# A change to a kernel

A Trainium2 kernel in raw Bass. Each change is traced through the code before it is run; then its result is given, and at the end why.

## The inputs

From the reference program:

~~~python
D_MODEL = 1024
BATCH = 1
SEQ = 256
DEPTH = 2
ATTN_HEADS = 16
HEAD_DIM = 64
ATTN_WIDTH = ATTN_HEADS * HEAD_DIM
IDX_HEADS = 8
IDX_DIM = 64
IDX_SCALE = (IDX_HEADS ** -0.5) * (IDX_DIM ** -0.5)
TOPK_MAX = 256
Q_BLOCK = 128
ROPE_THETA = 10000.0
D_INNER = 2 * D_MODEL
SSM_HEAD_DIM = 64
SSM_HEADS = D_INNER // SSM_HEAD_DIM
SSM_GROUPS = 4
HEADS_PER_GROUP = SSM_HEADS // SSM_GROUPS
D_STATE = 128
SSM_CONV = 4
SSM_CHUNK = 256
XBC_WIDTH = D_INNER + 2 * SSM_GROUPS * D_STATE
D_FF = 2816
FFN_CONV = 3
EPS = 1e-6
SPLITS = (ATTN_WIDTH, ATTN_WIDTH, ATTN_WIDTH, IDX_HEADS * IDX_DIM, IDX_DIM, IDX_HEADS,
          D_INNER, XBC_WIDTH, SSM_HEADS, D_MODEL, D_MODEL)
IN_WIDTH = sum(SPLITS)
SPLIT_POINTS = tuple(int(v) for v in np.cumsum(SPLITS)[:-1])
MLA_HEADS = 8
MLA_NOPE = 64
MLA_ROPE = 32
MLA_QK = MLA_NOPE + MLA_ROPE
MLA_V = 64
MLA_Q_RANK = 384
MLA_KV_RANK = 256
ROPE_BASE = 10000.0
GLA_HEADS = 4
GLA_DK = 64
GLA_DV = 128
GLA_GATE_RANK = 16
GLA_TAU = 16.0
def setup_inputs(seed=0):
    out = dict(first_inputs(seed))
    for name, value in second_inputs(seed + 1).items():
        if name != "x":
            out[name + "_2"] = value
    return out
def setup_inputs(seed=0):
    import zlib
    import numpy as np
    out = dict(_drawn_inputs(seed))
    spreads = {}
    factors = {'q_norm_g': 6.884,
     'k_norm_g': 6.712,
     'ssm_conv_b': 8.0,
     'd_skip': 3.078,
     'ffn_conv_b': 8.0,
     'norm1_g_2': 3.066,
     'mla_q_norm_g_2': 8.0,
     'mla_kv_norm_g_2': 8.0,
     'mla_q_head_g_2': 8.0,
     'mla_k_head_g_2': 8.0,
     'gla_b_gate_2': 3.114,
     'gla_out_g_2': 6.472,
     's5_lam_re_2': 64.0,
     's5_lam_im_2': 24.192,
     's5_b_re_2': 33.864,
     's5_b_im_2': 34.128,
     's5_c_re_2': 34.016,
     's5_c_im_2': 34.672,
     's5_log_dt_2': 25.488,
     's5_b_glu_2': 62.724,
     'gate_b_2': 8.0,
     'norm2_g_2': 4.225}
    for name, (base, spread) in spreads.items():
        noise = np.random.default_rng([zlib.crc32(name.encode()), seed]).standard_normal(out[name].shape)
        drawn = base * np.exp(spread * noise) if base else spread * noise
        out[name] = __import__('jax').numpy.asarray(drawn.astype(out[name].dtype))
    for name, factor in factors.items():
        out[name] = (out[name] * factor).astype(out[name].dtype)
    return out
~~~

## The kernel

This version passes the check below. Parts that the changes do not touch are left out, as marked.

~~~python
from contextlib import ExitStack
import numpy as np
import concourse.bass as bass
from concourse import mybir
F32 = mybir.dt.float32
F32R = mybir.dt.float32r
I32 = mybir.dt.int32
ACT = mybir.ActivationFunctionType
ALU = mybir.AluOpType
T = 256
NEG = -1e30
GONE = -3e38
# ... lines 13 to 25 left out
    at, n = {}, 0
# ... lines 27 to 35 left out
    at, n = {}, 0
    for name, k in CONSTS:
        at[name] = (n, k)
# ... lines 39 to 41 left out
    at, n = const_columns()
# ... lines 43 to 78 left out
class Unit:
    def __init__(self, block, parts, src, mode):
        self.block, self.parts, self.src, self.mode = block, parts, src, mode
        self.nk = block[3]
        self.n = sum(m for _, m in block[4])
        self.first = self.last = False
class Group:
    def __init__(self, kind, l, gi, units):
        self.kind, self.l, self.gi, self.units = kind, l, gi, units
        self.key = (kind, l, gi)
def split_group(kind, l, gi, name, KC, halves, src, cross=False):
    per = sum(m for segs in halves for _, m in segs)
    if KC * per <= SLOT:
        at, parts = 0, []
# ... lines 93 to 96 left out
        return Group(kind, l, gi, [Unit((name, l, 0, KC, tuple(s for g in halves for s in g)), parts, src, "split")])
    units = []
    for k0 in range(0, KC, 8):
        for h, segs in enumerate(halves):
            units.append(Unit((name, l, k0, min(8, KC - k0), tuple(segs)), [(h, 0, sum(m for _, m in segs))], src,
                              "split"))
    return Group(kind, l, gi, units)
def groups_of(kind, l, name, KC, c0, n, src):
    return [split_group(kind, l, gi, name, KC, halves, src) for gi, halves in enumerate(pair_banks(chunks(c0, n)))]
def tokens_group(kind, l, gi, name, parts, width):
    units = []
    for k0, nk, segs in parts:
        m = sum(x for _, x in segs)
        units.append(Unit((name, l, k0, nk, tuple(segs)), [(0, 0, m)], "h", ("tokens", width)))
    return Group(kind, l, gi, units)
def stage_a(l):
# ... lines 113 to 126 left out
    out = groups_of("res", l, "w_out", 8, 0, 8, "m")
    return (iq + ik + dt + xc[:4] + [q[0], k[0]] + xc[4:8] + [q[1], k[1]] + v + xc[8:] + [q[2], k[2], q[3], k[3]]
            + ga + gm + z + ao + so + out)
def stage_b(l):
    up = [split_group("up", l, j, "w_up", 8, [[(128 * j, 128)], [(2816 + 128 * j, 128)]], "h") for j in range(22)]
    return up + groups_of("res", l, "w_down", 22, 0, 8, "f1")
def native_group(kind, l, gi, name, KC, halves, src, mode="native"):
    at, parts = 0, []
# ... lines 135 to 138 left out
    return Group(kind, l, gi, [Unit((name, l, 0, KC, tuple(s for g in halves for s in g)), parts, src, mode)])
def stage_c(l):
# ... lines 141 to 150 left out
    uq = [native_group("q2", l, i, "mla_w_uq_2", 3, g, "cq") for i, g in enumerate(pair_banks(chunks(0, 8, 96)))]
    uk = [native_group("k2", l, i, "mla_w_ukv_2", 2, g, "ckv")
# ... lines 153 to 156 left out
    b = [groups_of("b%d" % i, l, "w_br_%s_2" % nm, 4, 0, 8, src)
         for i, (nm, src) in enumerate((("mla", "mla"), ("gla", "gla"), ("s5", "glu")))]
    glu = groups_of("glu", l, "s5_w_glu_2", 4, 0, 4, "s5")
    out = groups_of("res", l, "w_out_2", 8, 0, 8, "m2")
    return (su + cq + ckv + pe + glr + gq + gk + gv + gr + uq + uk + uv + g[1] + b[1] + g[0] + g[2] + b[0] + glu
            + b[2] + out)
def stage_d(l):
    return groups_of("ff", l, "w_ff1_2", 8, 0, 32, "h") + groups_of("res", l, "w_ff2_2", 32, 0, 8, "f2")
STAGES = [(stage_a, 0), (stage_b, 0), (stage_a, 1), (stage_b, 1), (stage_c, 0), (stage_d, 0), (stage_c, 1),
          (stage_d, 1)]
class Plan:
    def __init__(self):
        self.units, self.groups, self.base, self.stage_of = [], [], [], []
        offset, nsplit, prev = 0, 0, {}
        by_half = {}
        for st, (build, l) in enumerate(STAGES):
            self.base.append(len(self.units))
            for g in build(l):
                g.stage = st
                g.bank = len(self.groups) % 2
                g.before = prev.get(g.bank)
                prev[g.bank] = g
                for x in g.units:
                    x.group, x.stage, x.i = g, st, len(self.units)
# ... lines 181 to 186 left out
                        x.half_before = by_half.get(x.half)
                        by_half[x.half] = x.i
                        nsplit += 1
                    self.units.append(x)
                g.units[0].first = g.units[-1].last = True
# ... lines 192 to 197 stand in the diff
            [g for g in self.groups if g.stage == st][-1].closing = True
        self.closing = [[g for g in self.groups if g.stage == st][-1] for st in range(8)]
        for x in self.units:
            b = self.base[x.stage + 1] - self.base[x.stage]
            x.pool = x.split and STAGES[x.stage][0] is stage_b and x.i - self.base[x.stage] < 44 and x.i % 4 == 3
class Sig:
    def __init__(self, sem):
        self.sem, self.at, self.n, self.counted = sem, {}, 0, False
    def inc(self, *key, by=1):
        self.n += by
        if key:
            assert self.counted == (key in self.at) and (not self.counted or self.at[key] == self.n), key
            self.at[key] = self.n
        return self.sem
# ... lines 212 to 216 left out
    def then_inc(self, *a):
        return self
# ... lines 219 to 225 left out
        self.eng, self.seen = eng, {}
    def wait_ge(self, *events):
        for sem, value in events:
            if self.seen.get(sem.name, 0) < value:
                self.eng.wait_ge(sem, value)
                self.seen[sem.name] = value
class Lane:
    def __init__(self, sig, name, banks, scratch):
        self.b, self.s = banks, scratch
        self.P, self.A, self.V, self.G = (sig(f"{name}_{e}") for e in ("tensor", "scalar", "vector", "gpsimd"))
def turn_ticks(first, n, num, den):
    return [first + (num * i) // den for i in range(n)]
# ... lines 238 to 242 left out
    "ssd": [9, 11, 13] + [17, 19, 21, 23, 25, 27] + [29, 31, 33, 35, 37, 39] + [45, 47, 49, 51, 53, 55]
           + [57, 59, 61, 63, 65, 67] + [69],
    "gate0": [76, 78, 80], "gate1": [80, 82, 84], "gate2": [84, 86, 88], "gate3": [88, 90, 92],
    "cuto": [81, 83],
}
# ... lines 248 to 256 stand in the diff
def program(nc, io):
    plan = Plan()
    units = plan.units
    ctx = ExitStack()
    with ctx:
        def sb(name, shape, dt=F32):
            return ctx.enter_context(nc.sbuf_tensor(name, shape, dt))
        def sem(name):
            return ctx.enter_context(nc.semaphore(name))
        sigs = []
        def sig(name):
            sigs.append(Sig(sem(name)))
            return sigs[-1]
# ... lines 270 to 277 stand in the diff
        cols = sb("cols", [128, NCOL])
        rows = sb("rows", [128, 128])
        trig = sb("trig", [128, 2, T])
        mod = sb("mod", [128, 2, 48])
        nsc = sb("nsc", [128, 16])
        small_at = int(nc.sbuf_base)
        small = sb("small", [128, 1200])
# ... lines 285 to 290 stand in the diff
        FFP = [[nc.alloc_sbuf_tensor_at(f"ff{i}{part}", [128, n, T], F32R, offset=base + 4 * j * n * T)
                for j, part in enumerate("hl")] for i, n in ((1, 22), (2, 32))]
        def over(name, off, n):
            return nc.alloc_sbuf_tensor_at(name, [128, n, T], F32R, offset=base + 4 * off)
        scr = sb("scr", [128, 9, 512])
        bank = [ctx.enter_context(nc.psum_tensor(f"bank{i}", [128, 512], F32)) for i in range(8)]
# ... lines 297 to 313 left out
        def twice(ap):
            return ap.unsqueeze(1).to_broadcast([ap.shape[0], 2, ap.shape[1]])
# ... lines 316 to 321 left out
        OTL, OTH = over("otl", oQ, 8), over("oth", oXD, 8)
        XCL, XCH = over("xcl", oXC, 16), over("xch", oK, 16)
        adabuf, silc = ar(oADA, 1024), ar(oSC, 1024)
        a2, n2 = {}, 0
        for nm, n in (("QH", 2048), ("KH", 2048), ("VV", 1024), ("OA", 1024), ("CQ", 768), ("CKV", 512), ("GQ", 512),
# ... lines 327 to 333 left out
        QH, KH = ar(a2["QH"], 8, T), ar(a2["KH"], 8, T)
# ... lines 335 to 351 left out
        LA, LB = Lane(sig, "lane_a", bank[2:4], [scr[:, 0, :], scr[:, 1, :]]), Lane(
            sig, "lane_b", bank[4:6], [scr[:, 2, :], scr[:, 3, :]])
        LC = Lane(sig, "lane_c", bank[6:8], [scr[:, 4, :], scr[:, 5, :], scr[:, 6, :]])
# ... lines 355 to 362 left out
        ev_scalar, ev_vector = sig("bank_scalar"), sig("bank_vector")
# ... lines 364 to 366 left out
        FREED_BY_VECTOR = {"dt", "xc", "ao", "so", "res", "up", "pe", "b0", "b1", "b2"}
        def bank_free(g):
            return (ev_vector if g.kind in FREED_BY_VECTOR else ev_scalar)(*g.key, g.stage)
# ... lines 370 to 381 left out
        def h_ready(st, c):
            return norm_vector("lo", st, c)
        agenda = {}
        for st, (build, l) in enumerate(STAGES):
            for table, of in ((A_TICKS, stage_a), (C_TICKS, stage_c)):
                if build is of:
                    for name, slots in table.items():
                        for s in slots:
                            agenda.setdefault(plan.base[st] + s, []).append((name, l))
        for l in range(2):
            st = 3 + 2 * l
            for s in S5_TICKS[STAGES[st][0]]:
                agenda.setdefault(plan.base[st] + s, []).append(("s5set", l))
        ada_at = {}
        for n, j in enumerate(range(16, 48)):
            ada_at[plan.base[0] + 1 + 3 * n] = (0, j)
            ada_at[plan.base[2] + 1 + 3 * n] = (1, j)
        for j in range(16):
            ada_at[plan.base[1] + 1 + 4 * j] = (1, j)
        def act_set(x):
            return 6 if x in (ACT.Ln, ACT.Exp, None) else 18 if x in (ACT.Silu, ACT.Tanh, ACT.Sin) else None
        def sync_program(e):
# ... lines 404 to 408 left out
            for x in units:
                if x.i >= NSLOT:
                    p.wait_ge(raw_free(units[x.i - NSLOT]))
                src = io["w"][x.offset:x.offset + 128 * x.nk * x.n].rearrange("(p f) -> p f", p=128)
                e.dma_start(raw(x), src).then_inc(weights_in[x.i % NSLOT].inc(x.i, by=16), 16)
            dst = io["out"].rearrange("p (a b) -> p a b", b=T)
            for gi in range(4):
                p.wait_ge(ev_vector("res", 1, gi, 7))
# ... lines 417 to 419 left out
        def tensor_program(e):
            p = Prog(e)
            def mm(out, pairs, start=True, stop=True):
                for i, (a, b) in enumerate(pairs):
                    ins = e.matmul(out, a, b, start=(start and i == 0), stop=(stop and i == len(pairs) - 1))
                return ins
# ... lines 426 to 434 left out
            def attn(l, L, par):
                kw, c0 = 128 * (par + 1), 128 * par
                p.wait_ge(ev_scalar("iq", l, par, 2 * l))
                mm(L.b[0][:, :], [(con("perm"), flat(IQ[:, 2 * par:2 * par + 2, :]))]).then_inc(L.P.inc("iq", l), 1)
                yield
                if par == 0:
                    p.wait_ge(ev_scalar("ik", l, 0, 2 * l), L.V("iqs", l))
                    mm(L.b[0][:, 0:T], [(con("perm"), IK)]).then_inc(L.P.inc("ik", l), 1)
                yield
                for i in range(4):
                    p.wait_ge(LA.V("iq", l), LB.V("iq", l), LA.V("ik", l))
# ... lines 446 to 463 left out
            def rope_pe(L, l, bi, xq, xk, ones, perm, n):
# ... lines 465 to 467 left out
                mm(L.b[1][0:n, :], [(ones, L.s[1][0:n, :])]).then_inc(L.P.inc("ss", l, bi), 1)
# ... lines 469 to 471 left out
                mm(L.b[1][0:n, :], [(perm, xk)]).then_inc(L.P.inc("turn", l, bi), 1)
# ... lines 473 to 500 left out
            def ssd(l):
# ... lines 502 to 509 left out
                mm(b[0:64, 384:512], [(adt2[:, 64:128], low)], start=False).then_inc(L.P.inc("cs", l), 1)
# ... lines 511 to 520 left out
                for g in range(4):
# ... lines 522 to 528 left out
                    mm(b[:, T:384], [(bm[:, 128:T], cm[:, 128:T])]).then_inc(L.P.inc("cb", l, g), 1)
# ... lines 530 to 554 left out
            def gate(l, g):
# ... lines 556 to 558 left out
                mm(L.b[1][:, 0:T], [(con("ones"), L.s[0][:, T * j:T * j + T]) for j in range(2)]).then_inc(
# ... lines 560 to 562 left out
            def gla(l):
# ... lines 564 to 599 left out
                for h in range(5):
# ... lines 601 to 614 left out
                    if h:
                        p.wait_ge(L.A("osq", l, h - 1))
                        mm(L.b[(h - 1) % 2][:, T:512], [(con("ones"), L.s[(h - 1) % 2][:, 0:T])]).then_inc(
# ... lines 618 to 630 left out
            def heads(l, par):
# ... lines 632 to 637 left out
                for pr, before in ((par, None), (par + 2, par)):
                    yield from pair_pe(L, m, pr, before, par + 2, lambda h: QH[0:96, h, :], lambda h: KH[0:96, h, :],
                                       lambda h, t: VV2[:, t, 64 * h:64 * h + 64],
                                       ev_scalar("v2", l, 1, 4 + 2 * l))
            def s5(l):
                L = LC
                def inputs(q, h):
                    R = slice(32 * ((2 * q + h) % 4), 32 * ((2 * q + h) % 4) + 32)
                    p.wait_ge(ev_scalar("su", l, q // 4, 4 + 2 * l), s5_in(l))
                    for i in range(2):
                        ins = mm(L.b[h][:, i * T:i * T + T],
                                 [(SB5[R, i, 128 * (q // 2):128 * (q // 2) + 128], SU[R, q // 2, :])])
                    ins.then_inc(L.P.inc("in", l, q, h), 1)
                def y(q):
                    p.wait_ge(L.V("states", l, q))
                    for h in range(2):
# ... lines 654 to 656 left out
                        ins = mm(L.b[0][R, 0:T], [(SC5[:, i, 32 * t:32 * t + 32], sa[:, i * T:i * T + T])
# ... lines 658 to 678 left out
            SOURCE = {"h": (HTH, HTL), "m": (HTH, HTL), "m2": (HTH, HTL), "o": (OTH, OTL), "y": (XCH, XCL),
                      "f1": FFP[0], "f2": FFP[1], "mla": (BRH[0], BRL[0]), "gla": (BRH[1], BRL[1]),
                      "s5": (BRH[2], BRL[2]), "glu": (BRH[0], BRL[0])}
            def chunk_ready(x, k):
                l = x.group.l
                if x.src == "h":
                    return h_ready(x.stage, k)
                if x.src == "m":
                    return ev_vector("mixlo", l, k // 2)
                if x.src == "m2":
                    return ev_vector("mergelo", l, k // 2)
                if x.src == "o":
                    return LA.V("olo", l, k // 2)
                if x.src == "y":
                    return (LA, LB)[k // 4 % 2].V("ylo", l, k // 4, k // 2 % 2)
                if x.src == "f1":
                    return ev_vector("fflo", l, k)
                if x.src == "f2":
                    return ev_vector("ff2lo", l, k // 2)
                if x.src == "mla":
                    return LB.V("oalo", l, k // 2)
                if x.src == "gla":
                    return LA.V("oglo", l, k // 2)
                if x.src == "s5":
                    return LC.V("yslo", l, k // 2)
                if x.src == "glu":
                    return ev_vector("glulo", l, k // 2)
                return LB.V(x.src, l)
            def unit(x):
                g = x.group
                b = bank[g.bank]
                if x.split:
                    wh, wl = chunk3(half(WH, x), x), chunk3(half(WL, x), x)
# ... lines 712 to 715 left out
                if x.first and g.before:
                    p.wait_ge(bank_free(g.before))
                if x.mode == "split":
                    hi, lo = SOURCE[x.src]
                    k0, KC = x.block[2], g.units[-1].block[2] + g.units[-1].nk
                    for h, at, m in x.parts:
                        o = b[0:m, h * T:h * T + T]
                        for k in range(x.nk):
                            p.wait_ge(chunk_ready(x, k0 + k))
                            a, z = wh[:, k, at:at + m], wl[:, k, at:at + m]
                            mm(o, [(a, hi[:, k0 + k, :]), (a, lo[:, k0 + k, :])], start=(k0 + k == 0 and (h == 0 or KC <= 8)), stop=False)
                            ins = mm(o, [(z, hi[:, k0 + k, :])], start=False, stop=(k0 + k == KC - 1 and (x.last or KC <= 8)))
                elif x.mode == "native":
                    src = CQ if x.src == "cq" else CKV
                    p.wait_ge(chunk_ready(x, 0))
                    for h, at, m in x.parts:
                        ins = mm(b[0:m, h * T:h * T + T], [(wn[:, k, at:at + m], src[:, k, :]) for k in range(x.nk)])
                elif x.mode == "native tokens":
                    p.wait_ge(chunk_ready(x, 0))
                    for t in range(2):
                        ins = mm(b[:, t * T:t * T + x.n],
                                 [(CKV[:, k, 128 * t:128 * t + 128], wn[:, k, :]) for k in range(x.nk)])
                else:
                    width, k0 = x.mode[1], x.block[2]
                    for t in range(2):
                        tk = slice(128 * t, 128 * t + 128)
                        for k in range(x.nk):
                            p.wait_ge(chunk_ready(x, k0 + k))
                            c = k0 + k
                            pairs = [(HTH[:, c, tk], wh[:, k, :]), (HTL[:, c, tk], wh[:, k, :]),
                                     (HTH[:, c, tk], wl[:, k, :])]
                            ins = mm(b[:, t * width:t * width + x.n], pairs, start=(c + t == 0),
# ... lines 748 to 753 stand in the diff
                        p.wait_ge(bank_free(x.group.before))
                for k in range(8):
                    p.wait_ge(chunk_ready(xs[0], k))
                    for x in xs:
                        h, at, m = x.parts[0]
# ... lines 759 to 767 stand in the diff
            make = {"attn0": lambda l: attn(l, LA, 0), "attn1": lambda l: attn(l, LB, 1), "ssd": ssd,
                    "gate0": lambda l: gate(l, 0), "gate1": lambda l: gate(l, 1), "gate2": lambda l: gate(l, 2),
                    "gate3": lambda l: gate(l, 3), "cuto": lambda l: empty(2), "gla": gla, "norms": norms,
                    "heads0": lambda l: heads(l, 0), "heads1": lambda l: heads(l, 1), "cutm": lambda l: empty(1),
                    "s5": s5, "s5set": lambda l: empty(8)}
            live = {}
            for u in range(len(units) + 1):
                g = plan.ended.get(u - 3)
                if g and g.kind == "res" and g.gi == 2 and g.stage < 7:
                    p.wait_ge(norm_vector("sq", g.stage + 1, 2))
                    sums(5, square_sum, g.stage + 1, start=True)
                if u == len(units):
                    break
                if u in plan.base:
                    boundary(plan.base.index(u))
                for key in agenda.get(u, ()):
# ... lines 784 to 792 stand in the diff
            return scr[:, 5 + c // 2 % 2, T * (c % 2):T * (c % 2) + T]
        square_sum = scr[:, 8, 0:T]
        def urgent(g):
            return (g.kind in ("so", "b2") and g.gi == 3) or g.kind == "glu"
        def residual_ready(st, c):
            l = STAGES[st - 1][1]
            return ev_vector("res", l, c // 2, st - 1) if c % 2 else ev_vector("half", l, c // 2, st - 1)
# ... lines 800 to 802 left out
        def scalar_program(e):
# ... lines 804 to 822 left out
            def hi(x):
# ... lines 824 to 827 left out
            def rsqrt(out, src, n, S, *key, rows_=128):
                act(out, src, ACT.Ln, scale=1.0 / n, bias=con("eps", rows_=rows_)).then_inc(S.inc(), 1)
                p.wait_ge(S.now())
                act(out, out, ACT.Exp, scale=-0.5).then_inc(S.inc(*key), 1)
            def boundary(st):
# ... lines 833 to 846 left out
                for c in range(8):
                    p.wait_ge(norm_vector("t", st, c))
                    if ab:
                        ins = act(HTH[:, c, :], norm_tile(c), ACT.Identity, bias=mod[:, l, 24 * (st % 2) + c:][:, 0:1])
                    else:
                        ins = act(HTH[:, c, :], norm_tile(c), ACT.Copy)
                    ins.then_inc(norm_scalar.inc("hi", st, c), 1)
            def evac(g, s):
                k, l, gi = g.key
                ps, st = bank[g.bank], g.stage
# ... lines 857 to 861 left out
                if s == 0 and k in plain:
                    dst, how = plain[k]
                    if how == "pair":
                        ins = act(dst[:, 2 * gi:2 * gi + 2, :], v2(ps[:, :]), ACT.Copy)
                    else:
                        ins = act(dst[:, :, 256 * gi:256 * gi + 256], v2(ps[:, :]), ACT.Copy)
                    ins.then_inc(ev_scalar.inc(k, l, gi, st), 1)
                elif s == 0 and k == "ik":
                    act(IK, ps[:, 0:T], ACT.Copy).then_inc(ev_scalar.inc(k, l, gi, st), 1)
                elif s == 0 and k == "xc":
                    for h in range(2):
                        c = 2 * gi + h
                        act(XC[:, c, :], ps[:, h * T:h * T + T], ACT.Identity, scale=col("ssm_conv_w", l, 72 + c),
# ... lines 875 to 879 left out
                elif s == 0 and k in ("ga", "gm"):
                    dst = (GA if k == "ga" else GM)[:, 2 * gi:2 * gi + 2, :]
                    act(dst, v2(ps[:, :]), ACT.Tanh, scale=0.5).then_inc(ev_scalar.inc(k, l, gi, st), 1)
                elif s == 0 and k == "z":
                    if gi >= 2:
                        p.wait_ge(ev_vector("z", l, gi - 2))
                    act(scr[:, 7 + gi % 2, :], ps[:, :], ACT.Silu).then_inc(ev_scalar.inc(k, l, gi, st), 1)
                elif s == 1 and k == "so":
                    p.wait_ge(ev_vector("mix", l, gi))
                    c = slice(2 * gi, 2 * gi + 2)
                    act(HTH[:, c, :], GA[:, c, :], ACT.Copy).then_inc(ev_scalar.inc("mixhi", l, gi), 1)
                elif s == 1 and k == "res" and gi < 3 and st < 7:
# ... lines 892 to 917 left out
                elif s == 0 and k == "glr":
                    act(glr, ps[0:16, 0:T], ACT.Copy).then_inc(ev_scalar.inc(k, l, gi, st), 1)
                elif s == 0 and k == "gr":
                    act(GR[:, 2 * gi:2 * gi + 2, :], v2(ps[:, :]), ACT.Silu).then_inc(ev_scalar.inc(k, l, gi, st), 1)
                elif s == 0 and k in ("q2", "k2"):
                    n, off = (96, a2["QH"]) if k == "q2" else (64, a2["KH"])
                    act(ar(off + 512 * gi, 512, p1=n), ps[0:n, :], ACT.Copy).then_inc(ev_scalar.inc(k, l, gi, st), 1)
                elif s == 0 and k in ("g0", "g1", "g2"):
# ... lines 926 to 929 left out
                    if br == 2:
                        p.wait_ge(LA.P("pv", 4 + l, 3), LB.P("pv", 4 + l, 2))
# ... lines 932 to 936 left out
                elif s == 1 and k == "b2":
                    p.wait_ge(ev_vector("merge", l, gi))
                    c = slice(2 * gi, 2 * gi + 2)
                    act(HTH[:, c, :], MG[:, c, :], ACT.Copy).then_inc(ev_scalar.inc("mergehi", l, gi), 1)
# ... lines 941 to 952 left out
                elif s == 0 and k == "ff":
                    if gi >= 5:
                        p.wait_ge(ev_vector("ff2lo", l, gi - 5))
                    act(scr[:, gi % 5, :], ps[:, :], ACT.Relu).then_inc(ev_scalar.inc(k, l, gi, st), 1)
# ... lines 957 to 960 left out
            def rope_act(L, m, bi, xq, xk, n, width, ready):
                p.wait_ge(*ready)
# ... lines 963 to 1049 left out
            def gate(l, g):
                L = (LA, LB)[g % 2]
# ... lines 1052 to 1061 left out
                p.wait_ge(L.V("yn", l, g), LA.P("pv", l, 5), LB.P("pv", l, 7))
# ... lines 1063 to 1066 left out
            def cuto(l):
                for t in range(2):
                    p.wait_ge(LA.A("o", l, 5), LB.A("o", l, 7), LC.P("y", l, 15))
# ... lines 1070 to 1114 left out
            def norms(l):
                L = LB
# ... lines 1117 to 1122 left out
                        ins = act(L.s[1][:, 0:T], X[:, 2, :], ACT.Square)
                    ins.then_inc(L.A.inc(key + "sq", l), 1)
                    yield
                    p.wait_ge(L.P(key, l))
                    rsqrt(L.s[0][:, 0:T], L.b[0][:, 0:T], 128 * n, L.A, key + "rs", l)
                    yield
# ... lines 1129 to 1135 stand in the diff
                for pr in (par, par + 2):
                    yield from pair_act(L, m, pr, OA[:, pr, :], 96 ** -0.5, 16 * par)
            def cutm(l):
                p.wait_ge(LA.A("o", 4 + l, 3), LB.A("o", 4 + l, 2))
                for j in range(2):
                    c = slice(2 * j, 2 * j + 2)
                    act(BRH[0][:, c, :], OA[:, c, :], ACT.Copy).then_inc(LB.A.inc("oahi", l, j), 1)
                yield
            def s5set(l):
                L = LC
# ... lines 1146 to 1159 left out
            def s5(l):
                L = LC
# ... lines 1162 to 1176 left out
                p.wait_ge(L.V("ys", l, 3), L.G("ct", l, 7))
# ... lines 1178 to 1182 left out
            make = {"attn0": lambda l: attn(l, LA, 0), "attn1": lambda l: attn(l, LB, 1), "ssd": ssd,
                    "gate0": lambda l: gate(l, 0), "gate1": lambda l: gate(l, 1), "gate2": lambda l: gate(l, 2),
                    "gate3": lambda l: gate(l, 3), "cuto": cuto, "gla": gla, "norms": norms,
                    "heads0": lambda l: heads(l, 0), "heads1": lambda l: heads(l, 1), "cutm": cutm, "s5": s5,
# ... lines 1187 to 1205 left out
            for u in range(len(units) + 1):
                if u == 0:
                    for x in units[0:3]:
                        hi(x)
                if u < len(units) and u in plan.base:
                    boundary(plan.base.index(u))
                g = plan.ended.get(u - 1)
# ... lines 1213 to 1215 left out
                if u + 3 < len(units) and units[u + 3].split:
                    hi(units[u + 3])
                for s in range(3):
                    g = plan.ended.get(u - 1 - s)
                    if g and not urgent(g) and not (g.kind == "res" and s == 0):
# ... lines 1221 to 1226 left out
        def vector_program(e):
# ... lines 1228 to 1231 left out
            def lo(x):
# ... lines 1233 to 1235 left out
            def residual(g, l):
                st, ps = g.stage, bank[g.bank]
# ... lines 1238 to 1240 left out
                for h in range(2):
                    c = 2 * g.gi + h
                    x, y = XT[:, c, :], ps[:, h * T:h * T + T]
# ... lines 1244 to 1251 left out
                    ins.then_inc(ev_vector.inc("res" if h else "half", l, g.gi, st), 1)
            def boundary(st):
                if st:
                    residual(plan.closing[st - 1], STAGES[st - 1][1])
# ... lines 1256 to 1263 left out
                def low(c):
                    p.wait_ge(norm_scalar("hi", st, c))
                    h = HTH[:, c, :].bitcast(F32)
                    if st < 4:
                        ins = e.scalar_tensor_tensor(HTL[:, c, :], norm_tile(c), mod[:, l, 24 * (st % 2) + c:][:, 0:1],
                                                     h, ALU.add, ALU.subtract)
                    else:
                        ins = e.tensor_tensor(HTL[:, c, :], norm_tile(c), h, ALU.subtract)
                    ins.then_inc(norm_vector.inc("lo", st, c), 1)
# ... lines 1273 to 1287 left out
            def conv(name, ntap, l, cs, outs, ps, ready, g):
                nch = 24 if name == "ssm_conv" else 44
                at = list(ready)
                for d in range(1, ntap):
                    for h in range(2):
                        p.wait_ge(at[h])
                        ins = e.scalar_tensor_tensor(outs[h][:, d:T], ps[:, h * T:h * T + T - d],
                                                     col(name + "_w", l, (ntap - 1 - d) * nch + cs[h]),
                                                     outs[h][:, d:T], ALU.mult, ALU.add)
                        if d == ntap - 1 and h:
                            ins.then_inc(ev_vector.inc(*g.key, g.stage), 1)
# ... lines 1299 to 1301 left out
            def evac(g, s):
                k, l, gi = g.key
                ps, st = bank[g.bank], g.stage
# ... lines 1305 to 1307 left out
                if s == 0 and k == "dt":
                    src = v2(ps[:, 0:128])
                    p.wait_ge(in_rows("in"))
                    e.tensor_copy(v2(small[:, 64:80]), src[:, :, 0:8])
                    e.tensor_tensor(v2(dt), src[:, :, 8:40], twice(rows[:, 32 * l:32 * l + 32]), ALU.add).then_inc(
                        ev_vector.inc(k, l, gi, st), 1)
                elif s == 0 and k == "xc":
                    c = 2 * gi
                    conv("ssm_conv", 4, l, (c, c + 1), (XC[:, c, :], XC[:, c + 1, :]), ps,
                         [ev_scalar("conv", l, gi, 1)] * 2, g)
                elif s == 0 and k == "z":
                    p.wait_ge(ev_scalar(k, l, gi, st), LC.V("y", l, 2 * gi + 1))
                    x = flat(XC[:, c2, :])
                    e.tensor_tensor(x, x, scr[:, 7 + gi % 2, :], ALU.mult).then_inc(ev_vector.inc("z", l, gi), 1)
                elif s == 0 and k == "ao":
                    p.wait_ge(ev_scalar("ga", l, gi, st))
                    d = GA[:, c2, :]
                    e.scalar_tensor_tensor(d, d, 1.0, v2(ps[:, :]), ALU.add, ALU.mult).then_inc(
                        ev_vector.inc(k, l, gi, st), 1)
                elif s == 0 and k == "so":
                    p.wait_ge(ev_scalar("gm", l, gi, st))
                    d, a = GM[:, c2, :], GA[:, c2, :]
                    serial(e.scalar_tensor_tensor(d, d, 1.0, v2(ps[:, :]), ALU.add, ALU.mult), ev_vector, k, l, gi, st)
                    e.tensor_tensor(a, a, d, ALU.add).then_inc(ev_vector.inc("mix", l, gi), 1)
                elif s == 1 and k == "so":
                    p.wait_ge(ev_scalar("mixhi", l, gi))
                    e.tensor_tensor(HTL[:, c2, :], GA[:, c2, :], HTH[:, c2, :].bitcast(F32), ALU.subtract).then_inc(
                        ev_vector.inc("mixlo", l, gi), 1)
                elif s == 0 and k == "res":
                    residual(g, l)
                elif s == 1 and k == "res" and st < 7:
# ... lines 1339 to 1347 left out
                elif k == "up":
                    t = scr[:, gi % 5, :]
                    vv, gg = t[:, 0:T], t[:, T:512]
                    if s == 0:
                        conv("ffn_conv", 3, l, (gi, 22 + gi), (vv, gg), ps,
                             [ev_scalar("conv2", l, gi, 1)] * 2, g)
                    elif s == 1:
                        p.wait_ge(ev_scalar("gated", l, gi))
                        e.tensor_tensor(vv, gg, vv, ALU.mult).then_inc(ev_vector.inc("ff", l, gi), 1)
                    else:
                        p.wait_ge(ev_scalar("ffhi", l, gi))
# ... lines 1359 to 1366 stand in the diff
                        ev_vector.inc(k, l, gi, st), 1)
                elif s == 0 and k in ("b0", "b2"):
                    d, m = (GX if k == "b0" else G2)[:, c2, :], MG[:, c2, :]
                    p.wait_ge(ev_scalar("g" + k[1], l, gi, st))
                    serial(e.scalar_tensor_tensor(d, d, 1.0, v2(ps[:, :]), ALU.add, ALU.mult), ev_vector, k, l, gi, st)
                    e.tensor_tensor(m, m, d, ALU.add).then_inc(
                        ev_vector.inc("merge" if k == "b2" else "merge0", l, gi), 1)
                elif s == 1 and k == "b2":
                    p.wait_ge(ev_scalar("mergehi", l, gi))
                    e.tensor_tensor(HTL[:, c2, :], MG[:, c2, :], HTH[:, c2, :].bitcast(F32), ALU.subtract).then_inc(
                        ev_vector.inc("mergelo", l, gi), 1)
                elif k == "glu":
                    if s == 0:
                        p.wait_ge(ev_scalar(k, l, gi, st), LC.V("ys", l, 3))
# ... lines 1381 to 1410 left out
            def pair_dve(L, m, pr, before, mask, scale, si, ready):
                mx, nb, sm, rc = (small[:, si + 4 * i:si + 4 * i + 4] for i in range(4))
                p.wait_ge(L.P("qk", m, pr), *ready)
# ... lines 1414 to 1434 left out
            def turn(L, x, cosap, sinap, key, l):
# ... lines 1436 to 1438 left out
                e.tensor_tensor(v2(s, n), v2(b, n), sinap.unsqueeze(1).to_broadcast([128, n, T]), ALU.mult).then_inc(
                    L.V.inc(key + "s", l), 1)
                e.tensor_tensor(v2(x, n), v2(x, n), cosap.unsqueeze(1).to_broadcast([128, n, T]), ALU.mult).then_inc(
# ... lines 1442 to 1492 left out
            def ssd(l):
                L = LC
                p.wait_ge(L.A("exp", l))
                e.tensor_scalar(tmq, tmp, 1.0, None, ALU.add).then_inc(L.V.inc("one", l), 1)
# ... lines 1497 to 1507 left out
                e.tensor_tensor(adt2.rearrange("p (t n h) -> p t n h", t=2, n=2),
                                v2(dt).unsqueeze(2).to_broadcast(four),
                                ea.unsqueeze(1).unsqueeze(1).to_broadcast(four), ALU.mult).then_inc(
# ... lines 1511 to 1578 left out
            def gla(l):
# ... lines 1580 to 1600 left out
                p.wait_ge(L.G("zero", l))
# ... lines 1602 to 1671 left out
            def cutm(l):
                for j in range(2):
                    c = slice(2 * j, 2 * j + 2)
                    p.wait_ge(LB.A("oahi", l, j))
                    e.tensor_tensor(BRL[0][:, c, :], OA[:, c, :], BRH[0][:, c, :].bitcast(F32),
                                    ALU.subtract).then_inc(LB.V.inc("oalo", l, j), 1)
# ... lines 1678 to 1755 left out
            def s5(l):
                L = LC
                V, r = L.V, s5c(1)
                sets = [(L.s[0], L.s[1], L.b[0]), (L.s[2], SX, L.b[1])]
                def a(q, h):
# ... lines 1761 to 1763 left out
                    p.wait_ge(L.P("in", l, q, h), L.G("ct", l, q))
# ... lines 1765 to 1768 left out
                    rb = r[:, 2 * q + h:2 * q + h + 1].to_broadcast([128, T])
# ... lines 1770 to 1822 left out
            def ada(l, j, tile, ready):
                p.wait_ge(ready, start_scalar("c"))
# ... lines 1825 to 1837 left out
            make = {"attn0": lambda l: attn(l, LA, 0), "attn1": lambda l: attn(l, LB, 1), "ssd": ssd,
                    "gate0": lambda l: gate(l, 0), "gate1": lambda l: gate(l, 1), "gate2": lambda l: gate(l, 2),
                    "gate3": lambda l: gate(l, 3), "cuto": cuto, "gla": gla, "norms": norms,
                    "heads0": lambda l: heads(l, 0), "heads1": lambda l: heads(l, 1), "cutm": cutm, "s5": s5,
# ... lines 1842 to 1855 left out
            for u in range(len(units) + 1):
                if u == 0:
                    for x in units[0:3]:
                        lo(x)
                if u in plan.base:
                    boundary(plan.base.index(u))
                g = plan.ended.get(u - 1)
# ... lines 1863 to 1869 stand in the diff
                    g = plan.ended.get(u - 1 - s)
                    if g and not urgent(g) and not (g.kind == "res" and g.gi == 3):
                        evac(g, s)
                if u - 2 in ada_at:
                    l, j = ada_at[u - 2]
                    ada(l, j, adabuf, ada_in(l, j))
# ... lines 1876 to 1880 left out
        def gpsimd_program(e):
            p = Prog(e)
            def turns(l, qs):
                tab = [TF[:, i, :].rearrange("p (a b) -> p a b", b=16) for i in range(4)]
                S = LC.G
                p.wait_ge(LC.V("tf", l))
                for q in qs:
                    if q > 1:
                        p.wait_ge(LC.V("states", l, q - 2))
                    for h in range(2):
                        fr, fi, gr, gi = (t[:, 2 * q + h, :] for t in tab)
                        fast = lambda z: z.unsqueeze(1).to_broadcast([128, 16, 16])
                        slow = lambda z: z.unsqueeze(2).to_broadcast([128, 16, 16])
                        for i, (a, b, c, d, op) in enumerate(((gr, fr, gi, fi, ALU.subtract),
                                                              (gr, fi, gi, fr, ALU.add))):
                            o = CT[:, q % 2, i, 256 * h:256 * h + 256].rearrange("p (a b) -> p a b", b=16)
                            summed = S.now()
                            e.tensor_tensor(o, slow(a), fast(b), ALU.mult).then_inc(S.inc(), 1)
                            p.wait_ge(summed)
                            e.tensor_tensor(SG, slow(c), fast(d), ALU.mult).then_inc(S.inc(), 1)
                            p.wait_ge(S.now())
                            last = e.tensor_tensor(o, o, SG, op)
                            if h + i < 2:
                                last.then_inc(S.inc(), 1)
                    last.then_inc(S.inc("ct", l, q), 1)
            before = None
            for u in range(len(units)):
                if u + 3 < len(units) and units[u + 3].pool:
                    x = units[u + 3]
# ... lines 1910 to 1919 left out
                for l in range(2):
                    if u == plan.base[3 + 2 * l] + 36:
                        p.wait_ge(h_ready(3 + 2 * l, 7))
                        e.dma_start(flat(SC5), io["s5"][l, 0]).then_inc(s5_in.inc(by=16), 16)
                        e.dma_start(flat(SB5), io["s5"][l, 1]).then_inc(s5_in.inc(l, by=16), 16)
                        e.dma_start(wgate, io["wgate"][l]).then_inc(wgate_in.inc(l, by=16), 16)
                    if u == plan.base[4 + 2 * l] - 1:
                        turns(l, (0, 1))
                    if u == plan.base[4 + 2 * l]:
# ... lines 1929 to 1935 stand in the diff
        for s in sigs:
            s.n, s.counted = 0, True
        block = ctx.enter_context(nc.Block())
        @block.sync
        def _(eng):
# ... lines 1941 to 1953 left out
    return [x.block for x in units]
# ... lines 1955 to 1965 left out
    at, n = vec_columns()
# ... lines 1967 to 2002 left out
def declare(nc):
    at, n = vec_columns()
    shapes = {"w": [Plan().words], "cols": [128, n], "crow": [1024], "wada": [2, 48, 128, 1024], "cst": [128, const_columns()[1]], "xt": [128, 2048], "pos": [256],
              "rows": [128], "s5": [2, 2, 128, 1024], "wgate": [2, 16, 256]}
    io = {k: nc.dram_tensor("in_" + k, s, I32 if k == "pos" else F32, kind="ExternalInput").ap()
          for k, s in shapes.items()}
    io["out"] = nc.dram_tensor("out_0", [128, 2048], F32, kind="ExternalOutput").ap()
# ... lines 2010 to 2020 left out
~~~

## The check

Each version is built for the chip and then run in the instruction-level simulator with its race detector on. The run must end, and the outputs must be finite and agree with the reference within bounds. A version can fail by a data race, a semaphore race, a deadlock, NaN or inf, wrong values, a read of memory that it has not written, or a refusal by the build. The simulator fills memory that was never written with NaN and refuses most reads of bytes that still belong to an earlier tile.

## Change 1, to the kernel above

~~~diff
--- before.py
+++ after.py
@@ -192,6 +192,8 @@
                 g.end = g.units[-1].i
                 self.groups.append(g)
         self.base.append(len(self.units))
+        self.opens = set(self.base[:8]) | {g.units[0].i for g in self.groups
+                                           if g.kind == "res" and g.gi == 0 and g.stage in (0, 2, 4, 6)}
         self.words = offset
         self.ended = {g.end: g for g in self.groups}
         for st in range(8):
@@ -248,9 +250,9 @@
 C_TICKS = {
     "gla": [12, 16, 17, 18, 19, 21, 22, 23, 24, 25, 26, 27],
     "norms": [8, 9, 10, 11],
-    "heads0": [29, 30, 32, 34, 35, 37, 39, 40, 42, 44, 45, 47, 49, 50],
-    "heads1": [30, 31, 33, 35, 36, 38, 40, 41, 43, 45, 46, 48, 50, 51],
-    "cutm": [53],
+    "heads0": [30, 31, 34, 35, 36, 39, 40, 42, 43, 44, 46, 48, 49, 50],
+    "heads1": [32, 33, 36, 37, 38, 41, 42, 44, 45, 46, 48, 50, 51, 52],
+    "cutm": [55],
     "s5": turn_ticks(6, 32, 8, 5) + [57, 58, 59, 60, 61],
 }
 S5_TICKS = {stage_b: [48, 50, 52, 54, 56, 58, 60, 62], stage_d: [38, 40, 42, 44, 46, 48, 50, 52]}
@@ -270,8 +272,6 @@
         COL, NCOL = vec_columns()
         CON, NCON = const_columns()
         XT = sb("XT", [128, 8, T])
-        HTH = sb("HTH", [128, 8, T], F32R)
-        HTL = sb("HTL", [128, 8, T], F32R)
         WH = sb("WH", [128, NHALF, SLOT], F32R)
         WL = sb("WL", [128, NHALF, SLOT], F32R)
         cst = sb("cst", [128, NCON])
@@ -285,6 +285,8 @@
         csr = nc.alloc_sbuf_tensor_at("csr", [128, T], F32R, offset=small_at + 4 * 400)
         picks = sb("picks", [128, 32], F32R)
         ring = sb("ring", [128, NSLOT, SLOT])
+        HTH = sb("HTH", [128, 8, T], F32R)
+        HTL = sb("HTL", [128, 8, T], F32R)
         base = int(nc.sbuf_base)
         assert base % 32 == 0
         AR = sb("arena", [128, ARENA])
@@ -748,6 +750,7 @@
                                      stop=(c == 7 and t == 1))
                 ins.then_inc(unit_done.inc(x.i), 1)
             def opening(xs):
+                hi, lo = SOURCE[xs[0].src]
                 for x in xs:
                     p.wait_ge(lo_done(x))
                     if x.first and x.group.before:
@@ -759,9 +762,9 @@
                         wh, wl = chunk3(half(WH, x), x), chunk3(half(WL, x), x)
                         o = bank[x.group.bank][0:m, h * T:h * T + T]
                         alone = x is xs[2]
-                        mm(o, [(wh[:, k, :], HTH[:, k, :]), (wh[:, k, :], HTL[:, k, :])], start=(k == 0 and x.first),
+                        mm(o, [(wh[:, k, :], hi[:, k, :]), (wh[:, k, :], lo[:, k, :])], start=(k == 0 and x.first),
                            stop=False)
-                        ins = mm(o, [(wl[:, k, :], HTH[:, k, :])], start=False,
+                        ins = mm(o, [(wl[:, k, :], hi[:, k, :])], start=False,
                                  stop=(k == 7 and (x.last or alone)))
                         if k == 7:
                             ins.then_inc(unit_done.inc(x.i), 1)
@@ -784,9 +787,9 @@
                     if key not in live:
                         live[key] = make[key[0]](key[1])
                     next(live[key])
-                if u in plan.base:
+                if u in plan.opens:
                     opening(units[u:u + 3])
-                elif u - 1 not in plan.base and u - 2 not in plan.base:
+                elif u - 1 not in plan.opens and u - 2 not in plan.opens:
                     unit(units[u])
             assert all(next(s, "end") == "end" for s in live.values())
         def square_tile(c):
@@ -1129,7 +1132,7 @@
             def heads(l, par):
                 L, m, st = (LB, LA)[par], 4 + l, 4 + 2 * l
                 for bi in (par, par + 2):
-                    ready = [ev_scalar("q2", l, bi, st), ev_scalar("k2", l, bi, st), ev_vector("pe", l, 0, st)]
+                    ready = [ev_scalar("q2", l, bi, st), ev_scalar("k2", l, bi, st), LB.G("pe", l)]
                     ready += [L.V("oglo", l, 1) if par else L.V("ckv", l)] if bi == par else [L.V("k", m, par)]
                     yield from rope_act(L, m, bi, ar(a2["QH"] + 512 * bi, 512, p1=96),
                                         ar(a2["KH"] + 512 * bi, 512, p1=96), 96, 96, ready)
@@ -1359,8 +1362,7 @@
                         e.tensor_tensor(FFP[0][1][:, gi, :], vv, FFP[0][0][:, gi, :].bitcast(F32),
                                         ALU.subtract).then_inc(ev_vector.inc("fflo", l, gi), 1)
                 elif s == 0 and k == "pe":
-                    e.tensor_copy(KH[64:96, :, :], ps[64:96, 0:T].unsqueeze(1).to_broadcast([32, 8, T])).then_inc(
-                        ev_vector.inc(k, l, gi, st), 1)
+                    e.tensor_copy(KH[64:96, 0, :], ps[64:96, 0:T]).then_inc(ev_vector.inc(k, l, gi, st), 1)
                 elif s == 0 and k == "b1":
                     p.wait_ge(ev_scalar("g1", l, gi, st), LA.V("og", l, 3))
                     e.scalar_tensor_tensor(MG[:, c2, :], GX[:, c2, :], 1.0, v2(ps[:, :]), ALU.add, ALU.mult).then_inc(
@@ -1863,7 +1865,7 @@
                 if g and urgent(g):
                     evac(g, 0)
                     evac(g, 1)
-                for v in (() if u in plan.base else (u + 2, u + 3) if u + 1 in plan.base else (u + 2,)):
+                for v in (() if u in plan.opens else (u + 2, u + 3) if u + 1 in plan.opens else (u + 2,)):
                     if v < len(units) and units[v].split and not units[v].pool:
                         lo(units[v])
                 for s in range(3):
@@ -1929,7 +1931,12 @@
                         p.wait_ge(h_ready(4 + 2 * l, 7))
                         e.memset(AT.rearrange("p a b c -> p (a b c)"), 0.0).then_inc(LA.G.inc(), 1)
                         e.memset(SF.rearrange("p a b c -> p (a b c)"), 0.0).then_inc(LA.G.inc("zero", l), 1)
-                        turns(l, range(2, 8))
+                        turns(l, range(2, 6))
+                        p.wait_ge(LC.G("ct", l, 5), ev_vector("pe", l, 0, 4 + 2 * l))
+                        e.tensor_copy(KH[64:96, 1:8, :], KH[64:96, 0, :].unsqueeze(1).to_broadcast(
+                            [32, 7, T])).then_inc(LB.G.inc("pe", l), 1)
+                        p.wait_ge(LB.G("pe", l))
+                        turns(l, range(6, 8))
         posi = scr[:, 8, 0:T].bitcast(I32)
         for f in (sync_program, tensor_program, vector_program, scalar_program, gpsimd_program):
             f(Count())
~~~

### Trace

1. The hunks, in order.
 - Plan: new set `opens` = the eight stage bases plus the first unit of `res` group 0 in stages 0, 2, 4, 6.
 - `C_TICKS`: `heads0`, `heads1` and `cutm` move later.
 - HTH and HTL are allocated after `ring` instead of after XT.
 - `opening`: `hi, lo = SOURCE[xs[0].src]` replaces HTH/HTL in its matmuls.
 - The tensor loop tests `plan.opens`.
 - `heads` on Scalar waits for `LB.G("pe", l)` instead of the vector `pe` event.
 - Vector's `pe` evacuation copies only KH[64:96, 0, :].
 - Vector's `lo` schedule tests `plan.opens`.
 - GpSimd: turns 2..5, a copy into KH[64:96, 1:8, :] with an increment and a wait, then turns 6, 7.

2. Which units does the new opening take? `groups_of("res", l, "w_out", 8, 0, 8, "m")` gives four groups of two 128-column halves. The definition of SLOT is left out; `KC * per` is 8 × 256 = 2048. If that exceeds SLOT, as `alone = x is xs[2]` and the two-unit-per-group scheme expect, each group has two units. With O the first unit, the opening takes O and O+1 (group 0) and O+2 (first half of group 1, the other bank). All are split units with `k0` 0 and 8 chunks, which is what `range(8)` needs.

3. PSUM bits. At k=0, unit O has `start` true and clears group 0's bank. O+1 has `x.first` false, so its columns T..2T see clear bits and are overwritten, then accumulate. O+2 starts its own bank. The trio's stops fall at k=7 of O+1 and O+2; O never stops separately but its group does. Unit O+3 runs by `unit` with h=1 and start true because KC is 8. That clears bits over finished columns 0..T of group 1, but the data stay, as the Trainium skill's PSUM page says only bits are cleared. No later matmul adds there. This closes.

4. Can the opening wait for something behind itself? It waits `bank_free(x.group.before)` for so2 and so3 (or b2 groups 2 and 3). Those events come from Vector: `urgent(g)` evacuates group 3 at u=O, both phases, before `lo`. The chunk waits reach `mixlo`/`mergelo` 3, and the old `unit(O)` needed the same ones. For b2, KC 4 × 256 = 1024 may be one unit per group, so `mergehi` for group 2 is issued by Scalar at u=O after `hi(O+3)`. Does `hi(O+3)` wait for the opening? That needs the half reuse distance to be 3, and NHALF is left out. In the old code, the same distance would have made `hi(O+3)` wait for unit O, which itself waited for `mergelo` 2 behind it. That code finished, so the distance is at least 4 and `hi(O+3)` waits for O-1 or earlier, already issued. This closes.

5. Preparation of the trio. Scalar does `hi(units[u + 3])`, so O+2 is done at u=O-1. Vector at u=O-1 takes `(u + 2, u + 3)`, that is O+1 and O+2; at u=O nothing; at O+1 it takes O+3. Each of these units gets `lo` exactly once and before need. WL of O+2 replaces a half used at O-2 or before. `elif u - 1 not in plan.opens and u - 2 not in plan.opens` skips exactly O+1 and O+2 on the tensor engine. `unit_done` is incremented in the order O, O+1, O+2.

6. End of the list: `set(self.base[:8])` drops the ninth entry, len(units). At the tail, Vector's v lies past the list and `if v < len(units)` guards it. Tensor breaks at len(units). Nothing changes.

7. Agenda ticks deferred by the opening. Stage c by count has its output group near relative unit 71, and the last tick is 61. Stage a has it near 110, and the last tick is 92. No lane step falls within the trio. The name `lo` in `opening` is local, and `lo_done` is another name. This closes.

8. Layout. HTH and HTL are 8192 bytes per partition each and still precede `base`, so `base` keeps its value. `small_at` falls by 16384, alignment kept, and csr follows it. No total grows.

9. The pe row. Vector writes KH[64:96, 0, :] from PSUM partitions 64..95 and still increments `ev_vector("pe", ...)`, which frees the bank. GpSimd waits for that event, reads SBUF only, and writes slots 1..7 of partitions 64..95. These lie in its own cores' partitions 4 and 5, with no PSUM operand. The k2 evacuations write `p1=64`, partitions 0..63, so nothing overlaps. The old arena occupants were guarded before Vector's full-width write, and GpSimd follows that event.

10. Readers. `rope_act` now waits on `LB.G("pe", l)`, after the copy's completion. Tensor's later reads follow Scalar's squares, though their wait lines are left out. `LB.G` has no other increment in the printed lines, so its count is 1 and then 2. The wait after the copy precedes turns 6, whose CT tiles are separate.

11. Does the longer chain close a cycle? GpSimd reaches the copy after turn 5, and `p.wait_ge(LC.V("states", l, q - 2))` needs states 3. Scalar's first heads0 step is tick 30. s5 ticks are 6 + (8i)//5: i=14 gives 28, i=15 gives 30, i=16 gives 31. Thirty-two steps over 8 q suggest four per q, so states 3 at about i=15, tick 30. In the agenda list, heads0 comes before s5 at tick 30.

12. Following that tick: Scalar blocks in heads0, and Tensor's heads0 step likely waits for Scalar's squares. Vector must still reach its s5 step 15 with input (3,1) already issued by Tensor. The Vector heads step and the s5 generators are left out. In `norms`, Scalar's square step and its `rsqrt` step are separate yields, so a first Vector step that waits for nothing is plausible. The old tick 29 would fall before i=15, while the new tick is exactly 30, which fits a schedule fitted to this dependency. The cycle is neither proved nor excluded.

13. Late side. `heads1` ends at 52, and the g2 evacuation that waits for `LA.P("pv", 4 + l, 3)` comes near relative unit 55. `cutm` at 55 follows both, and `oalo` is needed by b0 near 61. q2 and k2 groups are evacuated by about tick 31, and the second ropes come later still. This closes.

14. Weighing: data, bank and count checks close. The riskiest new access is the GpSimd read and write of KH, closed for data by `p.wait_ge(LC.G("ct", l, 5), ev_vector("pe", l, 0, 4 + 2 * l))` and by the `LB.G("pe", l)` wait in `heads`. The remaining danger is a deadlock at tick 30 through states 3, resting on lines left out. A pass is the likelier forecast.

Verdict before the run: it passes the check (chance of passing: 71 in 100).

### Result

The version passed the check. It also gave the right result on a Trainium2 chip.

## Why change 1 passed

A near version failed with a data race:

~~~text
RaceCondition: Serialization hazard (Pool instruction with Q7 core 4 reading SBUF partitions 64-79 then Pool instruction with Q7 core 0 reading SBUF partitions 64-79): the earlier instruction is Pool instruction #184 and engine Pool is only synchronized with Pool instructions through #183 when the current instruction issues; two Q7 cores both reading, or both writing, the same 16 SBUF partitions at the same time can corrupt data and hang the Pool engine (seen on trn2 hardware). Make the Pool engine wait for the earlier instruction's completion before it issues the current one.
Earlier instruction:
[cut]
~~~

From that version to this one:

~~~diff
--- before.py
+++ after.py
@@ -1933,5 +1933,5 @@
                         e.memset(SF.rearrange("p a b c -> p (a b c)"), 0.0).then_inc(LA.G.inc("zero", l), 1)
                         turns(l, range(2, 6))
-                        p.wait_ge(ev_vector("pe", l, 0, 4 + 2 * l))
+                        p.wait_ge(LC.G("ct", l, 5), ev_vector("pe", l, 0, 4 + 2 * l))
                         e.tensor_copy(KH[64:96, 1:8, :], KH[64:96, 0, :].unsqueeze(1).to_broadcast(
                             [32, 7, T])).then_inc(LB.G.inc("pe", l), 1)
~~~

GpSimd now spreads the rotary key row with a `tensor_copy` on KH[64:96], placed between `turns(l, range(2, 6))` and `turns(l, range(6, 8))`. Pool cores are counted from the operand's start partition, so core 0 serves partitions 64-79 of this copy. Core 4 serves those partitions in the 128-partition `turns` instructions. The Trainium skill's GPSIMD page says consecutive Pool instructions are no barrier between the cores. The message supplies the deciding rule: two cores reading, or both writing, the same 16 partitions need a completion wait, even where the data are unrelated.

The near version waited only for `ev_vector("pe", l, 0, 4 + 2 * l)`. The message shows Pool synchronized through #183 while #184 was still open. That instruction is likely the last `tensor_tensor` of turn 5, and the later one likely the copy. Turn 5's last instruction carries `S.inc("ct", l, q)`, and `LC.G("ct", l, 5)` waits for exactly that completion. On the other side, `p.wait_ge(LB.G("pe", l))` completes the copy before turn 6 starts.

The same wait in `heads` covers the spread rows for Scalar, and the vector event covers the source row for GpSimd. The chip run of this version gave the right result; no chip run of the near version is shown.

The trace in hindsight. The forecast was right, but the trace missed the risk that the near version shows. Step 9 is false in "These lie in its own cores' partitions 4 and 5": the copy starts at partition 64, so cores 0 and 1 serve it, as the message's core 0 on 64-79 confirms. Steps 10 and 14 quoted both protecting waits but treated them as data order and separate CT tiles, not as core overlap. The tick sums of step 11 recount correctly: 28, 30 and 31. The pass settles the deadlock doubt of steps 11 and 12 for this schedule. Steps 2, 4, 7, 10, 12 and 13 leaned on left-out lines or guesses about SLOT, NHALF, unit counts and generator bodies.

To carry over. When a Pool instruction starting at a nonzero partition is put between full-width Pool instructions, count its cores from its start partition and check for a completion wait on both sides, even when the tensors are unrelated.
